# A change to a kernel

A Trainium2 kernel in Tile. Each change is traced through the code before it is run; then its result is given, and at the end why.

## The inputs

From the reference program:

~~~python
D_MODEL = 1024
BATCH = 1
SEQ = 256
DEPTH = 1
GRID_W = 64
CTX_LEN = 256
HEAD_DIM = 64
ROPE_THETA = 10000.0
NORM_EPS = 1e-6
Q_BLOCK = 128
DIFF_HEADS = 4
DIFF_V_DIM = 2 * HEAD_DIM
DIFF_WIDTH = DIFF_HEADS * DIFF_V_DIM
GQA_Q_HEADS = 8
GQA_KV_HEADS = 2
GQA_GROUP = GQA_Q_HEADS // GQA_KV_HEADS
GQA_WIDTH = GQA_Q_HEADS * HEAD_DIM
MIX_WIDTH = DIFF_WIDTH + GQA_WIDTH
GQA_KV_WIDTH = GQA_KV_HEADS * HEAD_DIM
IN_COLS = 3 * DIFF_WIDTH + GQA_WIDTH + 2 * GQA_KV_WIDTH
_IN_SPLITS = (DIFF_WIDTH, 2 * DIFF_WIDTH, 3 * DIFF_WIDTH,
              3 * DIFF_WIDTH + GQA_WIDTH, 3 * DIFF_WIDTH + GQA_WIDTH + GQA_KV_WIDTH)
PEER_HEADS = 8
PEER_N_KEYS = 128
PEER_N_EXPERTS = PEER_N_KEYS * PEER_N_KEYS
PEER_QUERY_DIM = 256
PEER_HALF = PEER_QUERY_DIM // 2
PEER_TOPK = 16
PEER_CHUNK = 128
DEPTH_2 = 2
MIX_WIDTH_2 = D_MODEL
FOURIER_WIDTH = MIX_WIDTH_2 // 2
N_HEADS = (MIX_WIDTH_2 - FOURIER_WIDTH) // HEAD_DIM
N_KV_HEADS = 2
KV_GROUP = N_HEADS // N_KV_HEADS
BLOCK = 128
def setup_inputs(seed=0):
    out = dict(first_inputs(seed))
    for name, value in second_inputs(seed + 1).items():
        if name != "x":
            out[name + "_2"] = value
    return out
def setup_inputs(seed=0):
    import zlib
    import numpy as np
    out = dict(_drawn_inputs(seed))
    spreads = {}
    factors = {'norm1_g': 8.0,
     'norm2_g': 8.0,
     'diff_lq1': 8.0,
     'diff_lq2': 3.224,
     'diff_subln_g': 7.713,
     'gqa_q_norm_g': 8.0,
     'gqa_k_norm_g': 8.0,
     'peer_wq': 3.511,
     'peer_subkeys': 3.488,
     'peer_u': 3.946,
     'peer_v': 3.521,
     'norm1_2': 3.694,
     'b_fourier_2': 3.774,
     'q_norm_2': 8.0,
     'k_norm_2': 8.0,
     'sink_2': 8.0,
     'g_fourier_out_2': 6.167,
     'g_attn_out_2': 5.327,
     'norm2_2': 5.524,
     'conv_b_2': 5.462}
    for name, (base, spread) in spreads.items():
        noise = np.random.default_rng([zlib.crc32(name.encode()), seed]).standard_normal(out[name].shape)
        drawn = base * np.exp(spread * noise) if base else spread * noise
        out[name] = __import__('jax').numpy.asarray(drawn.astype(out[name].dtype))
    for name, factor in factors.items():
        out[name] = (out[name] * factor).astype(out[name].dtype)
    return out
~~~

## The kernel

This version passes the check below. Parts that the changes do not touch are left out, as marked.

~~~python
import math
from contextlib import ExitStack
import concourse.bass as bass
import concourse.tile as tile
from concourse import mybir
from concourse._compat import with_exitstack
F32 = mybir.dt.float32
F32R = mybir.dt.float32r
BF16 = mybir.dt.bfloat16
U32 = mybir.dt.uint32
AF = mybir.ActivationFunctionType
OP = mybir.AluOpType
AX = mybir.AxisListType
PSUM = bass.MemoryType.PSUM
D = 1024
T = 256
NL = 2
NFT = 22
EPS = 1e-6
PRIO = 100
NEG = -3.0e38
# ... lines 22 to 29 stand in the diff
ROWS = {}
_o = 0
for _n, _w in (("gqn", 64), ("gkn", 64), ("lq1", 64), ("lk1", 64), ("lq2", 64), ("lk2", 64),
               ("qn2", 128), ("kn2", 128), ("sink", 16)):
    ROWS[_n] = (_o, _w)
    _o += _w
NROWS = _o
CONST = {}
_o = 0
for _n, _w in (("ident", 128), ("iota", 128), ("rope_a_c", 128), ("rope_a_s", 128), ("rope_b_c", 128),
               ("rope_b_s", 128), ("mask", 256)):
# ... lines 41 to 48 stand in the diff
    nc = tc.nc
    dbg = dbg or {}
    ve, sc, te, gp, sy = nc.vector, nc.scalar, nc.tensor, nc.gpsimd, nc.sync
    cp = ctx.enter_context(tc.tile_pool(name="cp", bufs=1))
    sm = ctx.enter_context(tc.tile_pool(name="sm", bufs=4))
    dp = ctx.enter_context(tc.tile_pool(name="dp", bufs=1, space=bass.MemoryType.DRAM))
    RW = "tile"
    pacc = ctx.enter_context(tc.tile_pool(name="pacc", bufs=4, space=PSUM))
    pps = ctx.enter_context(tc.tile_pool(name="pps", bufs=4, space=PSUM))
    def dump(name, ap):
        if name in dbg:
            sy.dma_start(dbg[name], ap)
# ... lines 61 to 68 stand in the diff
    def con(n):
        o, w = CONST[n]
        return cst[:, o:o + w]
    ident = con("ident")
    halfneg = cp.tile([128, 16], F32, name="halfneg")
    ve.memset(halfneg, -0.5)
    junk = cp.tile([128, 512], BF16, name="junk")
    cur = {}
    def streams(pool, nraw, nsplit):
        cur["pool"], cur["raw"], cur["split"] = pool, nraw, nsplit
    def load_raw(src, shape=None, tag="raw", bufs=None, q=None):
        raw = cur["pool"].tile([128, 1024], F32, name="raw", tag=tag, bufs=bufs or cur["raw"])
        dst = raw if shape is None else raw.rearrange("p (a b) -> p a b", a=shape)
        (q or sy).dma_start(dst, src)
        return raw
    def split(raw):
        hi = cur["pool"].tile([128, 1024], F32R, name="whi", bufs=cur["split"])
        lo = cur["pool"].tile([128, 1024], F32R, name="wlo", bufs=cur["split"])
        with tc.high_priority(PRIO):
            sc.activation(hi, raw, AF.Copy)
            ve.tensor_tensor(lo, raw, hi.bitcast(F32), op=OP.subtract)
        return hi, lo
    def load_w(src, shape=None):
        return split(load_raw(src, shape))
    def mm3(ps, whi, wlo, mhi, mlo, start, stop):
        te.matmul(ps, whi, mhi, start=start, stop=False)
        te.matmul(ps, whi, mlo, start=False, stop=False)
        te.matmul(ps, wlo, mhi, start=False, stop=stop)
    def rows_acc(accs, kts, weights, shi, slo, tail=2):
        last = len(kts) - 1
        def part(i, wt, t):
            hi, lo = wt
            for n in range(2):
                mm3(accs[t, n], shi(kts[i], t), slo(kts[i], t), hi[:, n * 512:(n + 1) * 512],
                    lo[:, n * 512:(n + 1) * 512], i == 0, i == last)
# ... lines 104 to 111 left out
    def new_accs():
        return {(t, n): pacc.tile([128, 512], F32, name="acc") for t in range(2) for n in range(2)}
    def rstd_of(ss, n, width):
        ms = sm.tile([128, 16], F32, name="ms")
        r = sm.tile([128, 16], F32, name="rs")
        ve.tensor_scalar(ms[:, :n], ss, 1.0 / width, EPS, op0=OP.mult, op1=OP.add)
        gp.tensor_tensor(r[:, :n], ms[:, :n], halfneg[:, :n], op=OP.pow)
        return r[:, :n]
    def chunk_sq(ss4, x3, t, n):
        sc.activation(junk, x3[:, t, n * 512:(n + 1) * 512], AF.Square, scale=1.0 / 32.0,
# ... lines 122 to 135 left out
    def transpose_split(pool, src, nb, dhi, dlo, scale, shift=None, diag=None):
        for b0 in range(0, nb, 2):
            ps = pps.tile([128, 2, T], F32, name="ps")
# ... lines 139 to 170 left out
    def norm_T(xn, x3, r, dhi, dlo, pool, scale, shift=None):
        scale_rows(xn, x3, r, 0, D)
        transpose_split(pool, lambda t, b: xn[:, t, b * 128:(b + 1) * 128], 8, dhi, dlo, scale, shift)
    def rope(pool, dst, src, tabc, tabs, H, a, half):
        s4 = src.rearrange("p (h a z i) -> p h a z i", h=H, a=a, z=2)
        t2 = pool.tile([128, 512], F32, name="rt2", bufs=1)[:, :H * 64]
        t1 = pool.tile([128, 512], F32, name="rt1", bufs=1)[:, :H * 64]
        t24 = t2.rearrange("p (h a z i) -> p h a z i", h=H, a=a, z=2)
        tb = tabs.rearrange("p (a z i) -> p a z i", a=a, z=2)
        ve.tensor_tensor(t1.rearrange("p (h d) -> p h d", h=H), src.rearrange("p (h d) -> p h d", h=H),
                         tabc.unsqueeze(1).to_broadcast([128, H, 64]), op=OP.mult)
        for z in range(2):
            for ai in range(a):
                ve.tensor_tensor(t24[:, :, ai, z, :], s4[:, :, ai, 1 - z, :],
                                 tb[:, ai, z, :].unsqueeze(1).to_broadcast([128, H, half]), op=OP.mult)
        t13 = t1.rearrange("p (h d) -> p h d", h=H)
        t23 = t2.rearrange("p (h d) -> p h d", h=H)
        ve.tensor_tensor(dst, t13, t23, op=OP.add)
    def gain_tab(pool, gain, tc_, ts_, a, half, name):
        c = pool.tile([128, 2, 64], F32, name=name + "c")
        s = pool.tile([128, 2, 64], F32, name=name + "s")
        ve.tensor_tensor(c, tc_.rearrange("p (t d) -> p t d", t=2), gain.unsqueeze(1).to_broadcast([128, 2, 64]), op=OP.mult)
        for ai in range(a):
            for z in range(2):
                o = (ai * 2 + z) * half
                g = (ai * 2 + 1 - z) * half
                ve.tensor_tensor(s[:, :, o:o + half], ts_.rearrange("p (t d) -> p t d", t=2)[:, :, o:o + half],
                                 gain[:, g:g + half].unsqueeze(1).to_broadcast([128, 2, half]), op=OP.mult)
        return c, s
    def head_rstd(pool, src, H):
        sq = pool.tile([128, 512], F32, name="sq", bufs=1)[:, :H * 64]
        sc.activation(sq, src, AF.Square)
        hs = sm.tile([128, 16], F32, name="hs")
        ve.tensor_reduce(hs[:, :H], sq.rearrange("p (h d) -> p h d", h=H), axis=AX.X, op=OP.add)
        return rstd_of(hs[:, :H], H, 64)
    def scale_heads(dst, src, r, H):
        ve.tensor_tensor(dst, src, r.unsqueeze(2).to_broadcast([128, H, 64]), op=OP.mult)
    def bcast_cols(dst, colap):
        for hh in range(2):
            ps = pps.tile([128, 4, 128], F32, name="ps")
            for b in range(4):
                te.matmul(ps[:, b, :], colap(hh * 4 + b).to_broadcast([128, 128]), ident, start=True, stop=True)
            sc.activation(dst[:, hh * 512:(hh + 1) * 512], ps, AF.Copy)
    modT = cp.tile([128, 48, 2], F32, name="modT")
    a2 = cp.tile([128, 8], F32, name="a2")
    p2s = ExitStack()
    p2 = p2s.enter_context(tc.tile_pool(name="p2", bufs=1, side="right", reuse_waits=RW))
    x1s = ExitStack()
    x_sb = x1s.enter_context(tc.tile_pool(name="x1p", bufs=1, side="right", reuse_waits=RW)).tile([128, 2, D], F32, name="x_sb")
    with ExitStack() as b1:
        streams(b1.enter_context(tc.tile_pool(name="st1", bufs=1)), 3, 2)
        p1 = b1.enter_context(tc.tile_pool(name="p1", bufs=1))
        p1w = b1.enter_context(tc.tile_pool(name="p1w", bufs=2))
        sT = p1.tile([128, 8, 32], F32, name="sT")
        gp.memset(sT, 0.0)
        sc.activation(sT[:, :, 0:2], col("cc", 0, 16).rearrange("p (k r) -> p k r", r=2), AF.Silu)
        mraw = {}
        def mod_load(n, pool, bufs, q):
            mraw[n] = []
            for j in range(4):
                raw = pool.tile([128, 2, 512], F32, name="mraw", bufs=bufs)
# ... lines 232 to 238 stand in the diff
                          start=(kt < 4), stop=(kt >= 4))
            del mraw[n]
            mr = p1w.tile([128, 512], F32, name="mr", bufs=1)
            sc.activation(mr, ps, AF.Copy)
            ps2 = pps.tile([128, 4, 4, 32], F32, name="ps")
            for b in range(4):
                te.transpose(ps2[:, b], mr[:, b * 128:(b + 1) * 128], ident)
            m2 = sm.tile([128, 4, 2], F32, name="m2")
            ve.tensor_reduce(m2, ps2[:, :, :, 0:2].rearrange("p b g r -> p b r g"), axis=AX.X, op=OP.add)
# ... lines 248 to 267 stand in the diff
                for t in range(2):
                    for n in range(2):
                        chunk_sq(ss4, src, t, n)
                dg = diags(rstd_halves(ss4), 2)
                for b0 in range(0, 8, 2):
                    ps = pps.tile([128, 2, T], F32, name="ps")
                    for b in range(2):
                        for t in range(2):
# ... lines 276 to 295 stand in the diff
        lsum = p1.tile([128, 2], F32, name="lsum")
        lam = p1.tile([128, 1], F32, name="lam")
        for i, (a, b) in enumerate((("lq1", "lk1"), ("lq2", "lk2"))):
            ve.tensor_tensor(lw, row(a), row(b), op=OP.mult)
            ve.tensor_reduce(lsum[:, i:i + 1], lw, axis=AX.X, op=OP.add)
        sc.activation(lsum, lsum, AF.Exp)
        ve.tensor_scalar(lam, lsum[:, 0:1], lsum[:, 1:2], 0.8 - 0.6 * math.exp(0.0), op0=OP.subtract, op1=OP.add)
        gqc, gqs = gain_tab(p1, row("gqn"), con("rope_a_c"), con("rope_a_s"), 2, 16, "gq")
        gkc, gks = gain_tab(p1, row("gkn"), con("rope_a_c"), con("rope_a_s"), 2, 16, "gk")
        rac = con("rope_a_c").rearrange("p (t d) -> p t d", t=2)
        ras = con("rope_a_s").rearrange("p (t d) -> p t d", t=2)
        qz = p1b.tile([128, 4, 2, T], F32, name="qz")
        kT = p1b.tile([128, 4, 2 * T], F32, name="kT")
        gqz = p1b.tile([128, 4, 2, T], F32, name="gqz")
        gkT = p1b.tile([128, 2 * T], F32, name="gkT")
        vv = p1b.tile([128, 4, 512], F32, name="vv")
        gv = p1b.tile([128, 4, 128], F32, name="gv")
# ... lines 313 to 341 stand in the diff
            q = p1w.tile([128, 8, 64], F32, name="prot")
            rope(p1w, q, raw, rac[:, t, :], ras[:, t, :], 8, 2, 16)
            ps = pps.tile([128, 4, 128], F32, name="ps")
            qf = q.rearrange("p h d -> p (h d)")
            for h in range(4):
# ... lines 347 to 367 stand in the diff
            sc.activation(vv[:, key_slot(t), :], accs[t], AF.Copy)
        mod_next(8)
        accs = project(1536, 512, (0, 1))
        for t in range(2):
            raw = p1w.tile([128, 512], F32, name="praw")
            sc.activation(raw, accs[t], AF.Copy)
            r = head_rstd(p1w, raw, 8)
# ... lines 375 to 384 stand in the diff
            ve.tensor_scalar(gqz[0:64, :, 0, t * 128:(t + 1) * 128], ps[0:64], 0.125, None, op0=OP.mult)
            sc.activation(gqz[64:128, :, 1, t * 128:(t + 1) * 128], ps[64:128], AF.Copy, scale=0.125)
        mod_next(9)
        accs = project(2048, 256, (0, 1, 2, 3))
        psk = pps.tile([128, 4, 128], F32, name="ps")
        for t in range(4):
            raw = p1w.tile([128, 128], F32, name="pkraw")
            sc.activation(raw, accs[t][:, 0:128], AF.Copy)
            ve.tensor_copy(gv[:, key_slot(t), :], accs[t][:, 128:256])
            r = head_rstd(p1w, raw, 2)
            k1 = p1w.tile([128, 2, 64], F32, name="pk1")
            if t < 2:
                rope(p1w, k1, raw, gkc[:, t, :], gks[:, t, :], 2, 2, 16)
            else:
                ve.tensor_tensor(k1, raw.rearrange("p (h d) -> p h d", h=2),
                                 row("gkn").unsqueeze(1).to_broadcast([128, 2, 64]), op=OP.mult)
            k2 = p1w.tile([128, 2, 64], F32, name="pk2")
            scale_heads(k2, k1, r, 2)
            te.transpose(psk[:, key_slot(t), :], k2.rearrange("p h d -> p (h d)"), ident)
        sc.activation(gkT, psk.rearrange("p a b -> p (a b)"), AF.Copy)
        mod_next(10)
        dump("qz", qz)
        dump("kT", kT)
# ... lines 408 to 410 left out
        o_cat = p2.tile([128, 2, D], F32, name="o_cat", tag="h2hi")
        pa = b1.enter_context(tc.tile_pool(name="pa", bufs=2))
        def softmax_p(lhsT, rhs, name):
            ps = pps.tile([128, 512], F32, name="ps")
            te.matmul(ps, lhsT, rhs, start=True, stop=True)
# ... lines 416 to 419 left out
            sc.activation(p, ps, AF.Exp, bias=m, accum_out=s)
# ... lines 421 to 423 left out
        def p_transpose(p, i):
            ps = pacc.tile([128, 4, 128], F32, name="acc")
            for k in range(4):
                te.transpose(ps[:, k, :], p[:, k * 128:(k + 1) * 128], ident)
# ... lines 428 to 433 left out
        for t in range(2):
            od = pacc.tile([128, 4, 128], F32, name="acc")
            for h in range(4):
                pr = [softmax_p(qz[:, h, i, t * 128:(t + 1) * 128], kT[:, h, :], "pp") for i in range(2)]
# ... lines 438 to 446 left out
            of = pa.tile([128, 4, 128], F32, name="of", bufs=1)
# ... lines 448 to 452 left out
            ve.tensor_tensor(o_cat[:, t, 0:512].rearrange("p (h d) -> p h d", h=4), of,
                             r.unsqueeze(2).to_broadcast([128, 4, 128]), op=OP.mult)
        mod_next(11)
        for t in range(2):
            for w in range(2):
                og = pacc.tile([128, 4, 128], F32, name="acc")
                rr = sm.tile([128, 4], F32, name="rr")
                for j in range(4):
# ... lines 461 to 463 left out
                    for k in range(4):
                        te.matmul(og[:, j, :], pt[:, k, :], gv[:, k, :], start=(k == 0), stop=(k == 3))
                ve.tensor_tensor(o_cat[:, t, 512 + w * 256:768 + w * 256].rearrange("p (j d) -> p j d", j=4),
                                 og[:, :, w * 64:(w + 1) * 64], rr.unsqueeze(2).to_broadcast([128, 4, 64]), op=OP.mult)
        dump("o_cat", o_cat)
        ve.scalar_tensor_tensor(a2, modT[:, 32:40, 0], 1.0, col("norm2_g", 0, 8), op0=OP.add, op1=OP.mult)
        s08 = p1.tile([128, 1], F32, name="s08")
        ve.tensor_scalar(s08, col("subln"), 1.0 - (0.8 - 0.6 * math.exp(0.0)), None, op0=OP.mult)
        oh = hhi[:, :, 0:T]
        ol = hlo[:, :, 0:T]
        transpose_split(pa, lambda t, b: o_cat[:, t, b * 128:(b + 1) * 128], 8, hhi, hlo,
# ... lines 475 to 477 left out
        bcast_cols(g1b, lambda b: modT[:, 16 + b, 0:1])
        accs = new_accs()
        rows_acc(accs, list(range(8)), lambda kt: load_w(w_out[kt * 128:(kt + 1) * 128, :]),
                 lambda kt, t: oh[:, kt, t * 128:(t + 1) * 128], lambda kt, t: ol[:, kt, t * 128:(t + 1) * 128])
        for t in range(2):
            for n in range(2):
                tmp = pa.tile([128, 512], F32, name="gtmp")
                ve.tensor_tensor(tmp, accs[t, n], g1b[:, n * 512:(n + 1) * 512], op=OP.mult)
                xs = x_sb[:, t, n * 512:(n + 1) * 512]
                ve.tensor_tensor(xs, xs, tmp, op=OP.add)
                chunk_sq(ss_x, x_sb, t, n)
        dump("x1", x_sb)
    IA = 88
    sy.dma_start(x_dram, x_sb)
    with ExitStack() as b2:
# ... lines 493 to 495 left out
        idx = p2.tile([128, 3, T], F32, name="idx")
        h2hi = p2.tile([128, 8, T], F32R, name="h2hi")
        h2lo = p2.tile([128, 8, T], F32R, name="h2lo")
        with tc.tile_pool(name="nt2", bufs=1, reuse_waits=RW) as nt:
            xn = nt.tile([128, 2, D], F32, name="xn")
            norm_T(xn, x_sb, rstd_halves(ss_x), h2hi, h2lo, nt, lambda b: a2[:, b:b + 1], lambda b: modT[:, 24 + b, 0:1])
        x1s.close()
# ... lines 503 to 509 stand in the diff
        def wstat_first(srcs, mhi, mlo, ps):
            wts = [load_w(a_) for a_ in srcs]
            for k0 in range(0, 8, 2):
                for (hi, lo), o in zip(wts, ps):
                    for k in (k0, k0 + 1):
                        mm3(o, hi[:, k * 128:(k + 1) * 128], lo[:, k * 128:(k + 1) * 128], mhi[:, k, :], mlo[:, k, :], k == 0, k == 7)
        qps = {}
        for g in range(3):
            qps[g] = pacc.tile([128, T], F32, name="acc")
        wstat_first([wq[g] for g in range(3)], h2hi, h2lo, [qps[g] for g in range(3)])
# ... lines 520 to 526 stand in the diff
        iota16 = con("iota")[:, 0:16]
        def routing():
            for t in range(2):
                s = pr.tile([128, 16, 128], F32, name="s")
                for g in range(4):
                    ps = pps.tile([128, 4, 128], F32, name="ps")
                    for k in range(4):
                        te.matmul(ps[:, k, :], qp[:, 4 * g + k, t * 128:(t + 1) * 128], skT[:, 4 * g + k, :], start=True, stop=True)
# ... lines 535 to 558 left out
                for h4 in range(2):
                    hs_ = slice(4 * h4, 4 * h4 + 4)
                    ve.tensor_tensor(cand[:, hs_], svv[:, hs_, 0, :].unsqueeze(3).to_broadcast([128, 4, 16, 16]),
                                     svv[:, hs_, 1, :].unsqueeze(2).to_broadcast([128, 4, 16, 16]), op=OP.add)
# ... lines 563 to 581 left out
                ve.tensor_tensor(w, bv, bv[:, :, 0:1].to_broadcast([128, 8, 16]), op=OP.subtract)
# ... lines 583 to 608 left out
                ps = pps.tile([128, 4, 128], F32, name="ps")
                te.transpose(ps[:, 0, :], ij[:, 0, :], ident)
                te.transpose(ps[:, 1, :], ij[:, 1, :], ident)
                te.transpose(ps[:, 2, :], w.rearrange("p h k -> p (h k)"), ident)
# ... lines 613 to 623 left out
        def gbuild():
            iota = con("iota")
            for g in range(T // 4):
                ts = slice(4 * g, 4 * g + 4)
                J = po[0].tile([128, 4, 128], F32, name="J")
                I = po[0].tile([128, 4, 128], F32, name="I")
                ib = iota.unsqueeze(1).to_broadcast([128, 4, 128])
                ve.tensor_tensor(J, ib, idx[:, 1, ts].unsqueeze(2).to_broadcast([128, 4, 128]), op=OP.is_equal)
                ve.tensor_tensor(I, ib, idx[:, 0, ts].unsqueeze(2).to_broadcast([128, 4, 128]), op=OP.is_equal)
                for k in range(4):
                    sc.activation(I[:, k, :], I[:, k, :], AF.Copy, scale=idx[:, 2, 4 * g + k:4 * g + k + 1])
                ps = pps.tile([128, 4, 128], F32, name="ps")
                for k in range(4):
                    te.matmul(ps[:, k, :], J[:, k, :], I[:, k, :], start=True, stop=True)
# ... lines 638 to 655 left out
        ph3 = ExitStack()
        bgen = bg()
        debt = 0.0
        RATE = 2.85
        alive = True
        for p in range(64):
            if 2 * p + 2 > IA and state["A1"] is None:
                while state["A1"] is None:
# ... lines 664 to 670 stand in the diff
                sc.activation(dst, ps, AF.Gelu)
            else:
                sc.activation(ps[:, :, :tau], ps[:, :, :tau], AF.Gelu)
                if tau < T:
                    sc.activation(dst[:, :, tau:], ps[:, :, tau:], AF.Gelu)
                ve.tensor_tensor(dst[:, :, :tau], ps[:, :, :tau], dst[:, :, :tau], op=OP.mult)
            state["icur"] = 2 * p + 2
            debt += RATE
# ... lines 679 to 683 left out
        for _ in bgen:
            pass
# ... lines 686 to 688 left out
        x_sb = ctx.enter_context(tc.tile_pool(name="x2p", bufs=1, side="right", reuse_waits=RW)).tile([128, 2, D], F32, name="x_sb2")
        sy.dma_start(x_sb, x_dram)
        with tc.tile_pool(name="p3", bufs=2, side="right", reuse_waits=RW) as p3:
            fin = p3.tile([128, D], F32, name="fin", bufs=1)
            gp.dma_start(fin, fin_in.partition_broadcast(128))
            gb = p3.tile([128, D], F32, name="g2b", bufs=1)
            bcast_cols(gb, lambda b: modT[:, 40 + b, 0:1])
            accs = new_accs()
            wsp = {}
            def w_split(i):
                p, k = divmod(i, 2)
                if p not in wsp:
# ... lines 701 to 704 left out
                    ve.tensor_tensor(wlo, wt, whi.bitcast(F32), op=OP.subtract)
# ... lines 706 to 708 left out
            rows_acc(accs, list(range(128)), lambda i: load_w(v_in[i * 128:(i + 1) * 128, :]),
# ... lines 710 to 712 left out
            for t in range(2):
                for n in range(2):
# ... lines 715 to 717 left out
                    xs = x_sb[:, t, ns]
                    ve.tensor_tensor(xs, xs, tmp, op=OP.add)
                    chunk_sq(ss_x, x_sb, t, n)
                    ve.tensor_tensor(xs, xs, fin[:, ns], op=OP.mult)
                    chunk_sq(ss_y, x_sb, t, n)
# ... lines 723 to 734 left out
    with ExitStack() as b3:
        pb = b3.enter_context(tc.tile_pool(name="pb", bufs=1, reuse_waits=RW))
        st3 = b3.enter_context(tc.tile_pool(name="st3", bufs=1, reuse_waits=RW))
        streams(st3, 3, 2)
        rows = pb.tile([128, NROWS], F32, name="rows2")
# ... lines 740 to 745 left out
        mhi = pb.tile([128, 4, 512], F32R, name="mhi")
        mlo = pb.tile([128, 4, 512], F32R, name="mlo")
        chi = pb.tile([128, 3, 2, 256], F32R, name="chi")
        clo = pb.tile([128, 3, 2, 256], F32R, name="clo")
        def dft_tables():
            for j in range(2):
                raw = load_raw(dft_in[:, j * 1024:(j + 1) * 1024])
# ... lines 753 to 755 left out
            raw = load_raw(dft_in[:, 2048:3072])
            for z in range(3):
                src = raw[:, min(z, 1) * 512:min(z, 1) * 512 + 512]
# ... lines 759 to 773 left out
        for l in range(NL):
            pat = ExitStack()
            pw = pat.enter_context(tc.tile_pool(name=f"pw{l}", bufs=2, side="right", reuse_waits=RW))
            hhi = pb.tile([128, 8, T], F32R, name="hhi", tag="h3hi")
            hlo = pb.tile([128, 8, T], F32R, name="hlo", tag="h3lo")
# ... lines 779 to 792 left out
            def project2(c0, width):
                kk = 1024 // width
                accs = [pacc.tile([128, 512], F32, name="acc") for t in range(2)]
                for j in range(8 // kk):
                    hi, lo = load_w(wqkv2[l, j * kk * 128:(j + 1) * kk * 128, c0:c0 + width].rearrange("(k p) f -> p k f", p=128), kk)
                    for t in range(2):
                        for k in range(kk):
                            kt = j * kk + k
# ... lines 801 to 806 left out
            psk = pps.tile([128, 4, 128], F32, name="ps")
            for t in range(2):
                raw = pw.tile([128, 128], F32, name="pkraw")
# ... lines 810 to 819 left out
            for t in range(2):
                raw = pw.tile([128, 512], F32, name="praw")
                sc.activation(raw, accs[t], AF.Copy)
                r = head_rstd(pw, raw, 8)
                q = pw.tile([128, 8, 64], F32, name="prot")
                rope(pw, q, raw, qc[:, t, :], qs[:, t, :], 8, 1, 32)
                q2 = pw.tile([128, 4, 2, 64], F32, name="prot2")
                ve.tensor_tensor(q2.rearrange("p j w d -> p w j d"), q.rearrange("p (w j) d -> p w j d", w=2),
                                 r.rearrange("p (w j) -> p w j", w=2).unsqueeze(3).to_broadcast([128, 2, 4, 64]), op=OP.mult)
                ps = pps.tile([128, 4, 128], F32, name="ps")
# ... lines 830 to 836 left out
            def split_ps(ps, h, lw_):
                sc.activation(h, ps, AF.Copy)
                ve.tensor_tensor(lw_, ps, h.bitcast(F32), op=OP.subtract)
            def scores(t):
# ... lines 841 to 844 left out
                for j in range(4):
                    ps = pps.tile([128, 2, T], F32, name="ps")
                    for w in range(2):
                        te.matmul(ps[:, w, :], qz[:, j, w, t * 128:(t + 1) * 128], kT2, start=(w == 0), stop=False)
                    o = (1 - t) * 128
                    te.matmul(ps[:, :, o:o + 128], identr, maskr[:, t].unsqueeze(1).to_broadcast([128, 2, 128]),
# ... lines 851 to 853 left out
                    for w in range(2):
                        sc.activation(p[:, j, w, :], ps[:, w, :], AF.Exp, bias=nm[:, j, w:w + 1], accum_out=s8[:, j, w:w + 1])
                es = sm.tile([128, 4, 2], F32, name="es")
                ve.tensor_tensor(es, jw(snk), nm, op=OP.add)
                sc.activation(es, es, AF.Exp)
                ve.tensor_tensor(s8, s8, es, op=OP.add)
                ve.reciprocal(s8, s8)
                return p, s8
            def values(t, p, s8):
                ogs = [pacc.tile([128, 4, 128], F32, name="acc") for w in range(2)]
                for j in range(4):
                    ps = pps.tile([128, 2, 2, 128], F32, name="ps")
                    for w in range(2):
                        for k in range(2):
                            te.transpose(ps[:, w, k, :], p[:, j, w, k * 128:(k + 1) * 128], ident)
# ... lines 869 to 873 left out
                    for w in range(2):
                        for k in range(2):
                            te.matmul(ogs[w][:, j, :], pt[:, w, k, :], v2[:, k, :], start=(k == 0), stop=(k == 1))
                for w in range(2):
                    ve.tensor_tensor(y_cat[:, t, 512 + w * 256:768 + w * 256].rearrange("p (j d) -> p j d", j=4),
                                     ogs[w][:, :, w * 64:(w + 1) * 64], s8[:, :, w:w + 1].to_broadcast([128, 4, 64]), op=OP.mult)
            def mix_part(z):
# ... lines 881 to 883 left out
                scale_rows(y_cat, y_cat, rstd_of(ss, 2, 512), z * 512, 512)
                gain = col("gao" if z else "gfo", l * 4, 4)
                transpose_split(pw, lambda t, b: y_cat[:, t, (4 * z + b) * 128:(4 * z + b + 1) * 128], 4,
                                hmhi[:, 4 * z:4 * z + 4, :], hmlo[:, 4 * z:4 * z + 4, :],
                                lambda b: gain[:, b:b + 1])
            uhi = pb.tile([128, 4, T], F32R, name="uhi", tag="ufhi")
            ulo = pb.tile([128, 4, T], F32R, name="ulo", tag="uflo")
# ... lines 891 to 897 stand in the diff
            pr0 = scores(0)
            rhi = pb.tile([128, 2, 640], F32R, name="rhi")
            rlo = pb.tile([128, 2, 640], F32R, name="rlo")
            for s in range(2):
                ps = pacc.tile([128, 512], F32, name="acc")
                for k in range(4):
                    mm3(ps, uhi[:, k, s * 128:(s + 1) * 128], ulo[:, k, s * 128:(s + 1) * 128], mhi[:, k, :], mlo[:, k, :], k == 0, k == 3)
                rf = pw.tile([128, 640], F32, name="rf")
# ... lines 906 to 910 left out
                ve.tensor_tensor(rlo[:, s, :], rf, rhi[:, s, :].bitcast(F32), op=OP.subtract)
# ... lines 912 to 916 left out
            for g in range(2):
                ps = pacc.tile([128, 2, T], F32, name="acc")
                for k in range(2):
                    first = True
                    for (o, z) in plan[2 * g + k]:
                        for s in range(2):
                            last = (o, z) == plan[2 * g + k][1] and s == 1
                            mm3(ps[:, k, :], rhi[:, s, o:o + 128], rlo[:, s, o:o + 128], chi[:, z, s, :], clo[:, z, s, :], first, last)
# ... lines 925 to 930 left out
            accs = [pacc.tile([128, 512], F32, name="acc") for t in range(2)]
            for j in range(2):
                hi, lo = load_w(wf2[l, j * 256:(j + 1) * 256, :].rearrange("(k p) f -> p k f", p=128), 2)
                for t in range(2):
                    for k in range(2):
                        b = 2 * j + k
                        mm3(accs[t], fhi[:, b, t * 128:(t + 1) * 128], flo[:, b, t * 128:(t + 1) * 128],
                            hi[:, k * 512:(k + 1) * 512], lo[:, k * 512:(k + 1) * 512], b == 0, b == 3)
            for t in range(2):
                ve.tensor_tensor(y_cat[:, t, 0:512], accs[t], bfb[:, l * 512:(l + 1) * 512], op=OP.add)
            mix_part(0)
            dump(f"ycat{l}", y_cat)
            def add_x(accs):
                ss = new_ss()
                for t in range(2):
                    for n in range(2):
                        xs = x_sb[:, t, n * 512:(n + 1) * 512]
                        ve.tensor_tensor(xs, accs[t, n], xs, op=OP.add)
                        chunk_sq(ss, x_sb, t, n)
                return ss
            accs = new_accs()
            rows_acc(accs, [4, 5, 6, 7, 0, 1, 2, 3], lambda kt: load_w(wo2[l, kt * 128:(kt + 1) * 128, :]),
# ... lines 953 to 955 left out
            hhi = pb.tile([128, 8, T], F32R, name="hhi", tag="h3hi")
            hlo = pb.tile([128, 8, T], F32R, name="hlo", tag="h3lo")
# ... lines 958 to 960 left out
            accs = {(t, n): pacc.tile([128, 512], F32, name="acc") for t in range(2) for n in range(2)}
# ... lines 962 to 975 left out
            with tc.manual_schedule():
# ... lines 977 to 980 left out
                ups = {n: pps.tile([128, T], F32, name="ps") for n in range(3)}
                for k0 in range(0, 8, 2):
                    for n in range(3):
                        hi, lo = wts[n]
# ... lines 985 to 987 left out
                for n, (z, f) in enumerate(seq):
# ... lines 989 to 998 left out
                    hi, lo = wts.pop(n)
# ... lines 1000 to 1006 left out
                    ps = ups.pop(n) if n in ups else pps.tile([128, T], F32, name="ps")
# ... lines 1008 to 1011 left out
                    cw = [col("conv_w", (l * 44 + ft) * 3 + i) for i in range(3)]
                    sc.activation(y, ps, AF.Identity, bias=col("conv_b", l * 44 + ft), scale=cw[1])
                    ve.scalar_tensor_tensor(y[:, 1:T], ps[:, 0:T - 1], cw[0], y[:, 1:T], op0=OP.mult, op1=OP.add)
                    ve.scalar_tensor_tensor(y[:, 0:T - 1], ps[:, 1:T], cw[2], y[:, 0:T - 1], op0=OP.mult, op1=OP.add)
# ... lines 1016 to 1024 left out
            dump(f"xb{l}", x_sb)
    sy.dma_start(out.rearrange("(t p) d -> p t d", p=128), x_sb)
def _tables():
    import numpy as np
    c = np.zeros((128, NCONST), np.float32)
    def put(n, a):
        o, w = CONST[n]
        c[:, o:o + w] = a.reshape(128, w)
    put("ident", np.eye(128, dtype=np.float32))
    put("iota", np.broadcast_to(np.arange(128, dtype=np.float32), (128, 128)))
    def rope_tab(angs):
        cc, ss = [], []
        for a in angs:
            cc += [np.cos(a), np.cos(a)]
            ss += [-np.sin(a), np.sin(a)]
        f = lambda z: np.concatenate(z, 1).astype(np.float32).reshape(2, 128, 64).transpose(1, 0, 2)
        return f(cc), f(ss)
    t = np.arange(256)
    fr = (np.float32(10000.0) ** (-np.arange(16, dtype=np.float32) / np.float32(16))).astype(np.float32)
    ang = lambda p, f: (p.astype(np.float32)[:, None] * f[None, :]).astype(np.float32).astype(np.float64)
# ... lines 1045 to 1047 left out
    inv = (np.float32(1.0) / (np.float32(10000.0) ** (np.arange(0, 64, 2, dtype=np.float32) / np.float32(64)))).astype(np.float32)
# ... lines 1049 to 1051 left out
    ok = np.abs(t[:, None] - t[None, :]) <= 128
    far = np.where(ok, 0.0, MASK).astype(np.float32)
    put("mask", np.concatenate([far[:128, 128:], far[128:, :128]], 1))
    w = np.arange(512)
    m = np.zeros((512, 512))
    m[:, :257] = np.cos(2 * np.pi * np.outer(w, np.arange(257)) / 512)
    m[:, 257:] = np.sin(2 * np.pi * np.outer(w, np.arange(1, 256)) / 512)
    m /= math.sqrt(256 * 512)
    th = 2 * np.pi * np.outer(t, t) / 256
    lay = lambda z, n: z.reshape(n, 128, -1).transpose(1, 0, 2).reshape(128, -1)
    dft = np.concatenate([lay(m, 4), lay(np.cos(th), 2), lay(np.sin(th), 2)], 1).astype(np.float32)
    return c, dft
def pack(inputs):
    import numpy as np
    g = {k: np.asarray(v) for k, v in inputs.items()}
# ... lines 1067 to 1077 stand in the diff
    stat = lambda a, n: a.reshape(8, 128, n, 128).transpose(2, 1, 0, 3).reshape(n, 128, 1024)
    w2 = g["w_in_2"]
    perm = np.concatenate([np.arange(257), np.arange(511, 256, -1)])
    arrs = dict(
        x=g["x"][0], ctx=g["ctx"][0], cols=cols, rows=rows, fin=g["final_norm_g"],
        bf=g["b_fourier_2"].reshape(-1), const=const, dft=dft, w_mod=g["w_mod"][0], w_in=g["w_in"][0],
        w_out=g["w_out"][0], wq=stat(g["peer_wq"][0], 16),
        skT=g["peer_subkeys"][0].reshape(16, 128, 128).transpose(2, 0, 1),
        u=g["peer_u"][0].reshape(128, 128, 8, 128).transpose(0, 3, 2, 1).reshape(128, 128, 1024),
        v=g["peer_v"][0],
        wu2=np.stack([stat(w2[l, :, :512], 4) for l in range(NL)]), wqkv2=w2[:, :, 512:], wf2=g["w_fourier_2"][:, perm, :],
        wo2=g["w_o_2"], wup2=np.stack([stat(g["w_up_2"][l], 44) for l in range(NL)]), wdn2=g["w_down_2"])
    return {k: f(v) for k, v in arrs.items()}
def kernel(**inputs):
# ... lines 1092 to 1104 left out
    return r.results[0]["out_0_dram"].reshape(1, T, D)
~~~

## The check

Each version is built for the chip and then run in the instruction-level simulator with its race detector on. The run must end, and the outputs must be finite and agree with the reference within bounds. A version can fail by a data race, a semaphore race, a deadlock, NaN or inf, wrong values, a read of memory that it has not written, or a refusal by the build. The simulator fills memory that was never written with NaN and refuses most reads of bytes that still belong to an earlier tile. Tile gives a tile its slot at its first write; tiles of one tag take their slots in the order in which the code first writes them, while other ready work may be reordered; a deadlock over slots is found when the kernel is built.

## Change 1, to the kernel above

~~~diff
--- before.py
+++ after.py
@@ -22,8 +22,8 @@
 MASK = -(2.0 ** 127)
 COLS = {}
 _o = 0
-for _n, _w in (("norm1_g", 8), ("norm2_g", 8), ("bmod", 48), ("subln", 1), ("norm1_2", 16), ("norm2_2", 16),
-               ("gfo", 8), ("gao", 8), ("conv_w", NL * 44 * 3), ("conv_b", NL * 44), ("cc", 16)):
+for _n, _w in (("cc", 16), ("norm1_g", 8), ("bmod", 48), ("norm2_g", 8), ("subln", 1), ("norm1_2", 16), ("norm2_2", 16),
+               ("gfo", 8), ("gao", 8), ("conv_w", NL * 44 * 3), ("conv_b", NL * 44)):
     COLS[_n] = (_o, _w)
     _o += _w
 NCOLS = _o
@@ -41,8 +41,6 @@
     CONST[_n] = (_o, _w)
     _o += _w
 NCONST = _o
-class K:
-    pass
 @with_exitstack
 def tile_kernel(ctx: ExitStack, tc: tile.TileContext, x_in, ctx_in, cols_in, rows_in, fin_in, bf_in, const_in,
                 dft_in, w_mod, w_in, w_out, wq, skT_in, u_in, v_in, wu2, wqkv2, wf2, wo2, wup2, wdn2, out, dbg=None):
@@ -61,8 +59,8 @@
     cols = cp.tile([128, NCOLS], F32, name="cols")
     cst = cp.tile([128, NCONST], F32, name="cst")
     x_dram = dp.tile([128, 2, D], F32, name="x_dram")
-    sy.dma_start(cols, cols_in)
-    sy.dma_start(cst, const_in)
+    sy.dma_start(cols[:, 0:72], cols_in[:, 0:72])
+    sy.dma_start(cst[:, 0:128], const_in[:, 0:128])
     def col(n, i=0, w=1):
         o, _ = COLS[n]
         return cols[:, o + i:o + i + w]
@@ -232,7 +230,7 @@
                 q.dma_start(raw, w_mod[j * 256:(j + 1) * 256, n * 512:(n + 1) * 512].rearrange("(k p) f -> p k f", p=128))
                 mraw[n].append(raw)
         def mod_mm(n):
-            ps = pacc.tile([128, 512], F32, name="acc")
+            ps = pps.tile([128, 512], F32, name="ps")
             for kt in range(8):
                 g = kt % 4
                 te.matmul(ps[32 * g:32 * g + 32, :], sT[:, kt, :], mraw[n][kt // 2][:, kt % 2, :],
@@ -248,20 +246,48 @@
             ve.tensor_tensor(modT[:, n * 4:(n + 1) * 4, :], m2,
                              col("bmod", n * 4, 4).unsqueeze(2).to_broadcast([128, 4, 2]), op=OP.add)
         rows = p1.tile([128, NROWS], F32, name="rows")
-        gp.dma_start(rows, rows_in.partition_broadcast(128))
         def row(n):
             o, w = ROWS[n]
             return rows[:, o:o + w]
         hhi = p1.tile([128, 8, 2 * T], F32R, name="hhi")
         hlo = p1.tile([128, 8, 2 * T], F32R, name="hlo")
         acol = p1.tile([128, 8, 2], F32, name="acol")
+        def project_part(accs, c0, width, js, between=None):
+            kk = 1024 // width
+            for j in js:
+                hi, lo = load_w(w_in[j * kk * 128:(j + 1) * kk * 128, c0:c0 + width].rearrange("(k p) f -> p k f", p=128), kk)
+                for t in accs:
+                    for k in range(kk):
+                        kt = j * kk + k
+                        mm3(accs[t][:, :width], hhi[:, kt, t * 128:(t + 1) * 128], hlo[:, kt, t * 128:(t + 1) * 128],
+                            hi[:, k * width:(k + 1) * width], lo[:, k * width:(k + 1) * width], kt == 0, kt == 7)
+        def project(c0, width, tiles, mod=None):
+            accs = {t: pacc.tile([128, 512], F32, name="acc") for t in tiles}
+            n = width // 128
+            project_part(accs, c0, width, range(n // 2))
+            if mod is not None:
+                mod_next(mod)
+            project_part(accs, c0, width, range(n // 2, n))
+            return accs
+        def modulate(b0):
+            ve.scalar_tensor_tensor(acol[:, b0:b0 + 4, :], modT[:, 8 + b0:12 + b0, :], 1.0,
+                                    col("norm1_g", b0, 4).unsqueeze(2).to_broadcast([128, 4, 2]), op0=OP.add, op1=OP.mult)
+            for r in range(2):
+                for b in range(b0, b0 + 4):
+                    z = xT[:, b, r * T:(r + 1) * T]
+                    h = hhi[:, b, r * T:(r + 1) * T]
+                    if b % 2 == 0:
+                        ve.tensor_scalar(z, z, acol[:, b, r:r + 1], modT[:, b, r:r + 1], op0=OP.mult, op1=OP.add)
+                    else:
+                        sc.activation(z, z, AF.Identity, scale=acol[:, b, r:r + 1], bias=modT[:, b, r:r + 1])
+                    sc.activation(h, z, AF.Copy)
+                    ve.tensor_tensor(hlo[:, b, r * T:(r + 1) * T], z, h.bitcast(F32), op=OP.subtract)
         with tc.tile_pool(name="nt", bufs=1, reuse_waits=RW) as nt:
             c_sb = p2.tile([128, 2, D], F32, name="c_sb", tag="h2hi")
+            sy.dma_start(x_sb, x_in.rearrange("(t p) d -> p t d", p=128))
+            mod_load(2, nt, 8, sy)
             mod_load(0, nt, 8, sy)
-            sy.dma_start(x_sb, x_in.rearrange("(t p) d -> p t d", p=128))
-            mod_load(1, nt, 8, sy)
             sy.dma_start(c_sb, ctx_in.rearrange("(t p) d -> p t d", p=128))
-            mod_mm(0)
             xT = nt.tile([128, 8, 2 * T], F32, name="xT")
             for r, src in ((0, x_sb), (1, c_sb)):
                 ss4 = new_ss()
@@ -276,20 +302,21 @@
                             te.matmul(ps[:, b, t * 128:(t + 1) * 128], src[:, t, (b0 + b) * 128:(b0 + b + 1) * 128],
                                       dg[:, t, :], start=True, stop=True)
                     sc.activation(xT[:, b0:b0 + 2, r * T:(r + 1) * T], ps, AF.Copy)
-                mod_load(2 + r, nt, 8, sy)
-                mod_mm(1 + r)
+                if r == 0:
+                    mod_mm(2)
+                    mod_mm(0)
+            modulate(0)
+            dk = {t: pacc.tile([128, 512], F32, name="acc") for t in range(4)}
+            project_part(dk, 512, 512, (0, 1))
+            mod_load(3, nt, 8, sy)
+            mod_load(1, nt, 8, sy)
             mod_mm(3)
-            ve.scalar_tensor_tensor(acol, modT[:, 8:16, :], 1.0,
-                                    col("norm1_g", 0, 8).unsqueeze(2).to_broadcast([128, 8, 2]), op0=OP.add, op1=OP.mult)
-            for b in range(8):
-                for r in range(2):
-                    z = xT[:, b, r * T:(r + 1) * T]
-                    if b < 2 or r == 0:
-                        ve.tensor_scalar(z, z, acol[:, b, r:r + 1], modT[:, b, r:r + 1], op0=OP.mult, op1=OP.add)
-                    else:
-                        sc.activation(z, z, AF.Identity, scale=acol[:, b, r:r + 1], bias=modT[:, b, r:r + 1])
-                sc.activation(hhi[:, b, :], xT[:, b, :], AF.Copy)
-                ve.tensor_tensor(hlo[:, b, :], xT[:, b, :], hhi[:, b, :].bitcast(F32), op=OP.subtract)
+            mod_mm(1)
+            modulate(4)
+            sy.dma_start(rows, rows_in.partition_broadcast(128))
+            sy.dma_start(cst[:, 128:], const_in[:, 128:])
+            sy.dma_start(cols[:, 72:], cols_in[:, 72:])
+            project_part(dk, 512, 512, (2, 3))
         dump("hhi", hhi.bitcast(F32))
         p1b = b1.enter_context(tc.tile_pool(name="p1b", bufs=1, reuse_waits=RW))
         lw = p1.tile([128, 64], F32, name="lw")
@@ -313,29 +340,30 @@
         for z in (qz, gqz):
             gp.memset(z[0:64, :, 1, :], 0.0)
             gp.memset(z[64:128, :, 0, :], 0.0)
-        def project(c0, width, tiles, mod=None):
-            kk = 1024 // width
-            accs = {t: pacc.tile([128, 512], F32, name="acc") for t in tiles}
-            for j in range(8 // kk):
-                if mod is not None and j == 2:
-                    mod_next(mod)
-                hi, lo = load_w(w_in[j * kk * 128:(j + 1) * kk * 128, c0:c0 + width].rearrange("(k p) f -> p k f", p=128), kk)
-                for t in tiles:
-                    for k in range(kk):
-                        kt = j * kk + k
-                        mm3(accs[t][:, :width], hhi[:, kt, t * 128:(t + 1) * 128], hlo[:, kt, t * 128:(t + 1) * 128],
-                            hi[:, k * width:(k + 1) * width], lo[:, k * width:(k + 1) * width], kt == 0, kt == 7)
-            return accs
         def key_slot(t):
             return t + 2 if t < 2 else t - 2
         st1 = cur["pool"]
-        mod_load(4, st1, 4, gp)
+        mod_load(4, st1, 4, sy)
         def mod_next(n):
             mod_mm(n)
             if n < 11:
                 mod_load(n + 1, st1, 4, gp)
-        accs = project(0, 512, (0, 1))
         mod_next(4)
+        for t in range(4):
+            raw = p1w.tile([128, 512], F32, name="praw")
+            sc.activation(raw, dk[t], AF.Copy)
+            if t < 2:
+                q = p1w.tile([128, 8, 64], F32, name="prot")
+                rope(p1w, q, raw, rac[:, t, :], ras[:, t, :], 8, 2, 16)
+                qf = q.rearrange("p h d -> p (h d)")
+            else:
+                qf = raw
+            ps = pps.tile([128, 4, 128], F32, name="ps")
+            for h in range(4):
+                te.transpose(ps[:, h, :], qf[:, h * 128:(h + 1) * 128], ident)
+            ks = key_slot(t)
+            sc.activation(kT[:, :, ks * 128:(ks + 1) * 128], ps, AF.Copy)
+        accs = project(0, 512, (0, 1), 5)
         for t in range(2):
             raw = p1w.tile([128, 512], F32, name="praw")
             sc.activation(raw, accs[t], AF.Copy)
@@ -347,21 +375,6 @@
                 te.transpose(ps[:, h, :], qf[:, h * 128:(h + 1) * 128], ident)
             ve.tensor_scalar(qz[0:64, :, 0, t * 128:(t + 1) * 128], ps[0:64], 0.125, None, op0=OP.mult)
             sc.activation(qz[64:128, :, 1, t * 128:(t + 1) * 128], ps[64:128], AF.Copy, scale=0.125)
-        accs = project(512, 512, (0, 1, 2, 3), 5)
-        for t in range(4):
-            raw = p1w.tile([128, 512], F32, name="praw")
-            sc.activation(raw, accs[t], AF.Copy)
-            if t < 2:
-                q = p1w.tile([128, 8, 64], F32, name="prot")
-                rope(p1w, q, raw, rac[:, t, :], ras[:, t, :], 8, 2, 16)
-                qf = q.rearrange("p h d -> p (h d)")
-            else:
-                qf = raw
-            ps = pps.tile([128, 4, 128], F32, name="ps")
-            for h in range(4):
-                te.transpose(ps[:, h, :], qf[:, h * 128:(h + 1) * 128], ident)
-            ks = key_slot(t)
-            sc.activation(kT[:, :, ks * 128:(ks + 1) * 128], ps, AF.Copy)
         mod_next(6)
         accs = project(1024, 512, (0, 1, 2, 3), 7)
         for t in range(4):
@@ -375,10 +388,8 @@
             q = p1w.tile([128, 8, 64], F32, name="prot")
             rope(p1w, q, raw, gqc[:, t, :], gqs[:, t, :], 8, 2, 16)
             q2 = p1w.tile([128, 4, 2, 64], F32, name="prot2")
-            scale_heads(q2.rearrange("p j w d -> p w j d"), q.rearrange("p (w j) d -> p w j d", w=2),
-                        r.rearrange("p (w j) -> p w j", w=2).unsqueeze(3).to_broadcast([128, 2, 4, 64]), 8) if False else \
-                ve.tensor_tensor(q2.rearrange("p j w d -> p w j d"), q.rearrange("p (w j) d -> p w j d", w=2),
-                                 r.rearrange("p (w j) -> p w j", w=2).unsqueeze(3).to_broadcast([128, 2, 4, 64]), op=OP.mult)
+            ve.tensor_tensor(q2.rearrange("p j w d -> p w j d"), q.rearrange("p (w j) d -> p w j d", w=2),
+                             r.rearrange("p (w j) -> p w j", w=2).unsqueeze(3).to_broadcast([128, 2, 4, 64]), op=OP.mult)
             ps = pps.tile([128, 4, 128], F32, name="ps")
             for j in range(4):
                 te.transpose(ps[:, j, :], q2[:, j].rearrange("p w d -> p (w d)"), ident)
@@ -503,7 +514,7 @@
         rt = ExitStack()
         pr = rt.enter_context(tc.tile_pool(name="pr", bufs=1, reuse_waits=RW))
         qp = pr.tile([128, 16, T], F32, name="qp")
-        def wstat(src, nb, mhi, mlo, ps):
+        def wstat(src, mhi, mlo, ps):
             hi, lo = load_w(src)
             for k in range(8):
                 mm3(ps, hi[:, k * 128:(k + 1) * 128], lo[:, k * 128:(k + 1) * 128], mhi[:, k, :], mlo[:, k, :], k == 0, k == 7)
@@ -520,7 +531,7 @@
         for g in range(16):
             if g >= 3:
                 qps[g] = pacc.tile([128, T], F32, name="acc")
-                wstat(wq[g], 8, h2hi, h2lo, qps[g])
+                wstat(wq[g], h2hi, h2lo, qps[g])
             sc.activation(qp[:, g, :], qps[g], AF.Copy)
         skT = pr.tile([128, 16, 128], F32, name="skT")
         sy.dma_start(skT, skT_in)
@@ -664,7 +675,7 @@
                     next(bgen)
             ps = pacc.tile([128, 2, T], F32, name="acc")
             for k in range(2):
-                wstat(u_in[2 * p + k], 8, h2hi, h2lo, ps[:, k, :])
+                wstat(u_in[2 * p + k], h2hi, h2lo, ps[:, k, :])
             tau = state["tau"]
             (dst, _, _), = Asl(2 * p, 2 * p + 2, 0, T)
             if tau == 0:
@@ -891,7 +902,7 @@
             for g in range(2):
                 ps = pacc.tile([128, 2, T], F32, name="acc")
                 for k in range(2):
-                    wstat(wu2[l, 2 * g + k], 8, hhi, hlo, ps[:, k, :])
+                    wstat(wu2[l, 2 * g + k], hhi, hlo, ps[:, k, :])
                 split_ps(ps, uhi[:, 2 * g:2 * g + 2, :], ulo[:, 2 * g:2 * g + 2, :])
             if l == 0:
                 dft_tables()
@@ -1067,11 +1078,11 @@
     f = np.ascontiguousarray
     colz = lambda a: a.reshape(-1, 128).T
     cols = np.concatenate([
-        colz(g["norm1_g"]), colz(g["norm2_g"]), colz(g["b_mod"]), colz(g["diff_subln_g"]), colz(g["norm1_2"]),
+        np.stack([g["c"].reshape(8, 128), g["c_ctx"].reshape(8, 128)], -1).transpose(1, 0, 2).reshape(128, -1),
+        colz(g["norm1_g"]), colz(g["b_mod"]), colz(g["norm2_g"]), colz(g["diff_subln_g"]), colz(g["norm1_2"]),
         colz(g["norm2_2"]), colz(g["g_fourier_out_2"]), colz(g["g_attn_out_2"]),
         g["conv_w_2"].reshape(NL, 3, 44, 128).transpose(3, 0, 2, 1).reshape(128, -1),
-        g["conv_b_2"].reshape(NL, 44, 128).transpose(2, 0, 1).reshape(128, -1),
-        np.stack([g["c"].reshape(8, 128), g["c_ctx"].reshape(8, 128)], -1).transpose(1, 0, 2).reshape(128, -1)], 1)
+        g["conv_b_2"].reshape(NL, 44, 128).transpose(2, 0, 1).reshape(128, -1)], 1)
     rows = np.concatenate([g[n].reshape(-1) for n in (
         "gqa_q_norm_g", "gqa_k_norm_g", "diff_lq1", "diff_lk1", "diff_lq2", "diff_lk2", "q_norm_2", "k_norm_2", "sink_2")])
     const, dft = _tables()
~~~

### Trace

1. Hunks, in order.
   - COLS reordered, with "cc" first and "norm2_g" after "bmod". Class K removed.
   - The loads of `cols` and `cst` are cut to columns 0:72 and 0:128.
   - `mod_mm` takes its accumulator from pps tag "ps" instead of pacc "acc".
   - The gpsimd load of `rows` is removed here. `project_part`, `project` and `modulate` are added. `mod_load(2)` now comes before `mod_load(0)`.
   - In the nt block: mod_mm(2) and mod_mm(0) after r=0, `modulate(0)`, four `dk` accumulators, half of the K projection, mods 3 and 1, `modulate(4)`, the late loads, and the second half.
   - The old `project` is removed, mod_load(4) moves to sync, and K is evacuated before the Q projection.
   - The dead `if False` arm is removed. `wstat` loses `nb` at three callers. `pack` reorders `cols`.

2. Does the column table match pack? COLS gives cc 0:16, norm1_g 16:24, bmod 24:72, norm2_g 72:80, subln 80. Pack concatenates the c/c_ctx stack (8*2=16), norm1_g, b_mod, norm2_g, subln, then the same tail through conv_b. `reshape(128, -1)` of the [128, 8, 2] stack keeps k outer and r inner, as `"p (k r)"` expects. The orders agree.

3. Is any column read before its write? Before the late load the reads are cc (up to 16), norm1_g b0..b0+3 (16:24) and bmod n*4..n*4+3 (24:72). All lie under 72. In `cst`, ident is 0:128, used by the transposes in `mod_mm` and, where shown, by `bcast_cols`. The first iota or rope read is `gain_tab` and `rac`, traced after `sy.dma_start(cst[:, 128:], ...)`. `row("lq1")` is likewise traced after the `rows` load, and norm2_g and subln come much later. Each read therefore has its writer ahead of it in the trace, and the dependency becomes a wait on that DMA's semaphore. The `diags` body is left out.

4. Is a partition broadcast on sync legal? It is a plain fp32 copy with a repeating source, and neither casts nor accumulates. The Trainium skill's DMA page ties cast and accumulate to GpSimd and says a source may repeat. Legal.

5. `mod_mm` in pps. ps is [128, 512] fp32 = 2048 bytes, one bank, and the tag's other tiles take one bank each too. For kt=0..3, g=0..3 the start matmul clears quadrant g; for kt=4..7 each accumulates once in its own quadrant. The PSUM page puts the zero region at bank × written quadrants, so quadrant 1's start does not clear quadrant 0. The ACT copy reads all 128 partitions, all written. pacc 4 + pps 4 = 8 banks, unchanged.

6. Can slots of "ps" cycle into a deadlock? One `mod_mm` needs ps, then ps2 after mr has copied ps. Both are consumed without needing a third. In the r loop each ps is freed by its ACT copy into xT. During `project_part` no pps tile stays open. `mr` has one buffer, read by four transposes that wait only for ps2. No cycle appears.

7. Does holding dk starve pacc? dk takes all four slots, first written t=0,1,2,3 at kt=0. Until `sc.activation(raw, dk[t], AF.Copy)` the code writes no other pacc tile: mods 3, 1 and 4 all use pps. The move of `mod_mm` out of pacc is what closes this, because mod_mm(3) sits between the two halves of the open groups. `project(0, ...)` then takes slots freed by dk[0] and dk[1], whose release needs only ACT.

8. modulate indices. n=0 fills modT 0:4, n=2 fills 8:12, n=1 fills 4:8 and n=3 fills 12:16. `modulate(0)` reads modT[8:12] into acol[0:4] and shifts modT[0..3]: exactly mods 2 and 0. `modulate(4)` reads modT[12:16] and shifts 4..7: mods 3 and 1. The inner loops cover r=0 columns 0:256 and r=1 columns 256:512, and xT is full for both since the r loop has ended. Block b=0: z = z*acol + shift, h = copy, lo = z - h. Last, b=7, r=1: ACT Identity with [128,1] pointers, then the same. All 16 tiles of hhi and hlo are written once.

9. K projection. kk = 1024//512 = 2. j=0,1 gives kt 0..3, which is hhi blocks 0..3 from modulate(0); j=2,3 gives kt 4..7 after modulate(4). start only at kt=0, stop at kt=7. Do the matmuls of mods 3 and 1 in between disturb the open groups? They write other banks, and the bits are per bank, so partial sums stay.

10. Weight streams. Raw slots 3: j=0,1,2 take 0,1,2 and j=3 reuses 0 after its split. whi/wlo slots 2: j=2 reuses slot 0 after kt 0 and 1 matmuls, which need only modulate(0). "mraw" in nt has 8 slots: mods 2 and 0 fill 0..7, mod 3 takes 0..3 after mod_mm(2), and mod 1 takes 4..7 after mod_mm(0). Both `mod_mm` calls are traced earlier than those loads, so sync's queue waits on completed work only. The later sync loads of rows, cst, cols and raw depend on nothing behind them.

11. New `project`. Width 512: n=4, halves (0,1) and (2,3). Width 256: n=2, kk=4, halves (0) and (1), so kt 0..3 and 4..7. The unprinted passing halves had four and two chunks too, by 8//kk. `mod_next` is defined before the first call of `project`. Mods run 4, 5 (inside Q), 6, 7, 8, 9, 10, 11, each after its load: mod_load(4) on sync, then n+1 from `mod_next`. st1's mraw has four slots, freed by `mod_mm(n)` just before the next load.

12. K evacuation before Q. praw, prot and rope tiles are the same code in p1w. qz is written later from its own accumulators. kT slots 2,3,0,1 cover 0:512. The memsets and the zero halves are untouched, so the scores see full operands.

13. Space. st1 and p1w were opened before nt and lie under it in either version, and their tags and counts are the same. nt keeps 8×4 KiB of mraw plus 16 KiB of xT. No growth.

14. Signatures. All three printed callers of `wstat` drop the argument, and `scale_heads` stays in use. No printed line uses K; left-out lines cannot be checked. The removed `if False` arm never ran, so the same multiply remains.

15. Weighing. The riskiest new access is the second half of dk accumulating across two interposed mods. It closes because `mod_mm` now writes pps banks and hhi 4..7 comes from modulate(4), traced first. The partial loads close at column 72 and column 128. The forecast is a pass, with left-out lines as the remaining doubt.

Verdict before the run: it passes the check (chance of passing: 88 in 100).

### Result

The version passed the check.

## Why change 1 passed

A near version deadlocked:

~~~text
DeadlockException: Deadlock detected!
Tile acc_340 (needed by I-341, InstMatmult from kernel.py::236) is waiting for a slot of tag 'acc' (without tag= or offset=, a tile's tag is its name) of pool 'pacc' (bufs=4); all of that tag's slots are held by acc_260, acc_261, acc_262, acc_263.
Tile mraw_530 (needed by I-531, InstDMACopy from kernel.py::230) is waiting for a slot of tag 'mraw' (without tag= or offset=, a tile's tag is its name) of pool 'st1' (bufs=4); all of that tag's slots are held by mraw_503, mraw_505, mraw_507, mraw_509.
[cut]
~~~

From that version to this one:

~~~diff
--- before.py
+++ after.py
@@ -231,5 +231,5 @@
                 mraw[n].append(raw)
         def mod_mm(n):
-            ps = pacc.tile([128, 512], F32, name="acc")
+            ps = pps.tile([128, 512], F32, name="ps")
             for kt in range(8):
                 g = kt % 4
~~~

The fragile place is the open K accumulation. `dk` takes all four `pacc` slots and `project_part(dk, 512, 512, (0, 1))` leaves its groups unfinished. The second half, `project_part(dk, 512, 512, (2, 3))`, reads `hhi` and `hlo` blocks 4 to 7. Those come from `modulate(4)`, which reads `modT` from `mod_mm(3)` and `mod_mm(1)`. With `ps = pacc.tile([128, 512], F32, name="acc")`, `mod_mm(3)` needs a fifth `acc` slot, while `dk` is released only after work that needs `mod_mm(3)`. The line `ps = pps.tile([128, 512], F32, name="ps")` breaks that cycle: its slots come back after reads (a copy for `ps`, a `tensor_reduce` for `ps2`) that need nothing from `dk`.

The near run shows this: `acc_340`, for an `InstMatmult`, waits while `acc_260` to `acc_263` hold the tag. The message places that matmul at line 236, which by the hunk's line numbers is the `te.matmul` of `mod_mm`. In code order the first `mod_mm` after the four `dk` tiles is `mod_mm(3)`. The wait of `mraw_530` in `st1` is likely a consequence, since mod 4's tiles cannot be consumed.

The old kernel also called `mod_next(mod)` inside `project` with four accumulators open. There the remaining projection did not depend on that mod, so ready work could finish and free slots. The deciding rule, four slots per tag held until their last use, is in the code and the message.

On a chip. No chip run of this version is shown, and a pass in the simulator leaves that open.

The trace in hindsight. The forecast was right. Step 7 decided it, with step 6 showing that `ps` has no cycle; steps 8 and 9 supply the dependency through `modulate(4)`, which step 7 does not spell out. Step 10 is false in "sync's queue waits on completed work only": the reused slots wait on `mod_mm(2)` and `mod_mm(0)`, which are earlier in the code, not thereby complete. Step 11 is false in "The unprinted passing halves": the removed `project` is printed, with `range(8 // kk)` giving four and two chunks. The pass settles, for the checker, step 3's late loads and step 14's doubt about left-out uses of `K`. Step 3 left the body of `diags` unseen.

To carry over. When a change splits an accumulation and puts other work between the halves, check whether the second half depends on that work and whether that work needs a slot of the tag the open accumulators fill.
